# A change to a kernel

A Trainium2 kernel in Tile for eight cores. Each change is traced through the code before it is run; then its result is given, and at the end why.

## The inputs

From the reference program:

~~~python
D_MODEL = 1024
BATCH = 1
SEQ = 1024
DEPTH = 2
N_META = 16
BLOCK = 128
MLA_HEADS = 4
Q_LORA = 256
KV_LORA = 256
QK_NOPE = 128
QK_ROPE = 64
QK_HEAD = QK_NOPE + QK_ROPE
V_HEAD = 128
MLA_WIDTH = MLA_HEADS * V_HEAD
RET_HEADS = 4
RET_HEAD = 128
RET_WIDTH = RET_HEADS * RET_HEAD
MIX_WIDTH = MLA_WIDTH + RET_WIDTH
IN_SIZES = (Q_LORA, KV_LORA, QK_ROPE, RET_WIDTH, RET_WIDTH, RET_WIDTH, RET_WIDTH)
N_IN = sum(IN_SIZES)
D_FF = -(-(8 * D_MODEL) // (3 * 256)) * 256
ROPE_BASE = 10000.0
EPS = 1e-6
NEG_INF = -1e30
kernel_name = "hybrid_mla_retention_swiglu"
_drawn_inputs = setup_float32
def setup_float32(seed: int = 0) -> dict:
    key = jax.random.key(0)
    ks = jax.random.split(key, 20)
    def w(k, shape, fan_in):
        return jax.random.normal(k, shape, jnp.float32) * fan_in ** -0.5
    def gain(k, shape):
        return 1.0 + 0.02 * jax.random.normal(k, shape, jnp.float32)
    return {
        "x": jax.random.normal(ks[0], (BATCH, SEQ, D_MODEL), jnp.float32),
        "meta_tokens": jax.random.normal(ks[1], (N_META, D_MODEL), jnp.float32),
        "attn_norm_g": gain(ks[2], (DEPTH, D_MODEL)),
        "w_in": w(ks[3], (DEPTH, D_MODEL, N_IN), D_MODEL),
        "q_a_norm_g": gain(ks[4], (DEPTH, Q_LORA)),
        "w_q_b": w(ks[5], (DEPTH, Q_LORA, MLA_HEADS * QK_HEAD), Q_LORA),
        "kv_a_norm_g": gain(ks[6], (DEPTH, KV_LORA)),
        "w_kv_b": w(ks[7], (DEPTH, KV_LORA, MLA_HEADS * (QK_NOPE + V_HEAD)), KV_LORA),
        "q_norm_g": gain(ks[8], (DEPTH, QK_HEAD)),
        "k_norm_g": gain(ks[9], (DEPTH, QK_HEAD)),
        "mla_out_norm_g": gain(ks[10], (DEPTH, MLA_WIDTH)),
        "ret_norm_g": gain(ks[11], (DEPTH, RET_WIDTH)),
        "ret_norm_b": 0.02 * jax.random.normal(ks[12], (DEPTH, RET_WIDTH), jnp.float32),
        "w_out": w(ks[13], (DEPTH, MIX_WIDTH, D_MODEL), MIX_WIDTH),
        "ffn_norm_g": gain(ks[14], (DEPTH, D_MODEL)),
        "w_gate_up": w(ks[15], (DEPTH, D_MODEL, 2 * D_FF), D_MODEL),
        "w_down": w(ks[16], (DEPTH, D_FF, D_MODEL), D_FF),
    }
def setup_float32(seed=0):
    import zlib
    import numpy as np
    out = dict(_drawn_inputs(seed))
    spreads = {}
    factors = {'q_a_norm_g': 4.605,
     'q_norm_g': 4.995,
     'k_norm_g': 4.458,
     'mla_out_norm_g': 3.331,
     'ret_norm_g': 6.061,
     'ret_norm_b': 5.621,
     'ffn_norm_g': 3.393}
    for name, (base, spread) in spreads.items():
        noise = np.random.default_rng([zlib.crc32(name.encode()), seed]).standard_normal(out[name].shape)
        drawn = base * np.exp(spread * noise) if base else spread * noise
        out[name] = __import__('jax').numpy.asarray(drawn.astype(out[name].dtype))
    for name, factor in factors.items():
        out[name] = (out[name] * factor).astype(out[name].dtype)
    return out
def setup_inputs():
    return {k: jnp.asarray(v).astype(jnp.bfloat16) for k, v in setup_float32(0).items()}
~~~

## The kernel

This version passes the check below. Parts that the changes do not touch are left out, as marked.

~~~python
import ml_dtypes
import numpy as np
import concourse.bass as bass
import concourse.tile as tile
from concourse import mybir
from concourse.replica_groups import get_hbm_peer
F32 = mybir.dt.float32
BF = mybir.dt.bfloat16
FH = mybir.dt.float16
ACT = mybir.ActivationFunctionType
ALU = mybir.AluOpType
AX = mybir.AxisListType
ALL = ("core_a", "core_b", "hbm")
GROUPS = [list(range(8))]
T = 130
EPS = 1e-6
NEG = -1e30
def input_shard_spec():
    return {"x": (None, ALL, None), "meta_tokens": (ALL, None)}
def host_tables():
    gam = 1.0 - 2.0 ** (-5.0 - np.arange(4, dtype=np.float64))
    lg = np.log(gam)
    idx = np.arange(128, dtype=np.float64)
    ks = 128.0 ** -0.5
    t = {}
    rope = np.zeros((8, 128, 4, T), np.float32)
    mask = np.zeros((8, 128, 1024), np.float32)
    coef = np.zeros((8, 128, 40), np.float32)
    mmask = np.full((8, 128, 64), NEG, np.float32)
    mdec = np.zeros((8, 128, 64), np.float32)
    def ang(dim, pos):
        inv = (10000.0 ** (-np.arange(0, dim, 2, dtype=np.float32) / np.float32(dim))).astype(np.float32)
        return (pos.astype(np.float32)[:, None] * inv[None, :]).astype(np.float32)
    for c in range(8):
# ... lines 35 to 37 left out
        rope[c, :, 0] = np.tile(np.cos(am).T, (4, 1))
        rope[c, :, 1] = np.tile(np.sin(am).T, (4, 1))
        rope[c, :, 2] = np.tile(np.cos(ar).T, (2, 1))
        rope[c, :, 3] = np.tile(np.sin(ar).T, (2, 1))
# ... lines 42 to 48 left out
        for h in range(4):
            for i in range(2):
                n = 2 * c + i
                mmask[c, h * 32 + 2:h * 32 + 32] = 0.0
                for k in range(n + 1):
                    mmask[c, h * 32 + i, h * 16 + k] = 0.0
                    mdec[c, h * 32 + i, h * 16 + k] = np.exp((n - 15) * lg[h])
    t["rope"] = rope.reshape(8 * 128, 4 * T)
    t["mask"] = mask.reshape(8 * 128, 1024).astype(ml_dtypes.bfloat16)
    zeta = np.stack([np.exp((127 - idx) * lg[h]) * ks for h in range(4)], 1)
# ... lines 59 to 67 left out
    def rot(D, n):
        m = np.zeros((128, 128))
        for b in range(n):
            for i in range(D // 2):
                m[b * D + i, b * D + i + D // 2] = -1.0
                m[b * D + i + D // 2, b * D + i] = 1.0
        return m
# ... lines 75 to 88 left out
def kernel(tc, ins, outs):
    nc = tc.nc
    V, S, G, P, SY = nc.vector, nc.scalar, nc.gpsimd, nc.tensor, nc.sync
# ... lines 92 to 96 left out
    with ExitStack() as st:
# ... lines 98 to 101 left out
        def mm(shape=(128, 512), dt=F32, n=None):
            return pp.tile(list(shape), dt, name="mm", tag="mm", bufs=8)
        SH = {"kh16": ("x16", 2), "rv16": ("x16", 2), "qh16": ("x16", 2), "rk_": ("rn", 1), "rqn": ("rn", 1), "sqn": ("sqn", 1),
              "sqn2": ("sqn", 1), "xt": ("b2k", 2), "mt": ("b2k", 2), "sq": ("b2k", 2), "om": ("b2k", 2), "hT": ("hg", 1), "identf": ("tt", 1), "onm": ("onm", 1), "on": ("on", 4),
              "sS0": ("aa", 1), "sS1": ("hg", 1)}
        def act(name, shape, dt, bufs=1):
            tag, bufs = SH.get(name, (name, bufs))
            return ap_.tile(list(shape), dt, name=name, tag=tag, bufs=bufs)
        def bc(ap, shape):
            return ap.to_broadcast(list(shape))
        st.enter_context(tc.manual_schedule(engines={mybir.EngineType.PE, mybir.EngineType.Activation, mybir.EngineType.DVE, mybir.EngineType.SP, mybir.EngineType.Pool}))
        ones = cp.tile([128, 768], BF, name="ones")
# ... lines 114 to 116 left out
        dum = cp.tile([128, 512], BF, name="dum")
        V.memset(dum[:], 0.0)
        epsc = cp.tile([128, 2], F32, name="epsc")
        V.memset(epsc[:, 0:1], EPS)
        V.memset(epsc[:, 1:2], 192 * EPS)
        def warm(n):
            pw = mm([128, 512])
            for i in range(n):
                P.matmul(pw[:], dum[:, 0:128], dum[:], start=True, stop=True)
        ga1 = cp.tile([16, 128], BF, name="ga1")
# ... lines 127 to 130 left out
        rope = cp.tile([128, 4, T], F32, name="rope")
        G.dma_start(out=rope[:].rearrange("p a t -> p (a t)"), in_=tabs["rope"][bass.ds(pid * 128, 128), :])
        ga2 = cp.tile([12, 256], BF, name="ga2")
        V.memset(ga2[:], 0.0)
        gb = cp.tile([40, 128], BF, name="gb")
# ... lines 136 to 138 left out
        mats = cp.tile([128, 640], FH, name="mats")
        S.dma_start(out=mats[:], in_=tabs["mats"][:, :])
        pc = cp.tile([128, 172], F32, name="pc")
        G.dma_start(out=pc[:], in_=tabs["percore"][bass.ds(pid * 128, 128), :])
        mask = cp.tile([128, 1024], BF, name="mask")
        G.dma_start(out=mask[:], in_=tabs["mask"][bass.ds(pid * 128, 128), :])
        S.dma_start(out=ga2[4:8, 0:128], in_=ins["q_a_norm_g"].rearrange("l (k p) -> (l k) p", p=128))
        S.dma_start(out=ga2[10:12, 0:192], in_=ins["q_norm_g"][:, :])
        cst = cp.tile([128, 1536], FH, name="cst")
# ... lines 148 to 161 left out
        qrz = cp.tile([128, 4, T], FH, name="qrz")
        V.memset(qrz[:], 0.0)
        pmz2 = cp.tile([128, 2, 128], FH, name="pmz2")
        V.memset(pmz2[:], 0.0)
        qmz = cp.tile([128, 3, 4, 32], FH, name="qmz")
        V.memset(qmz[:], 0.0)
        sz = cp.tile([128, 2, 128], FH, name="sz")
        V.memset(sz[:], 0.0)
        mallv = cp.tile([128, 512], FH, name="mallv")
        G.memset(mallv[:], 0.0)
        diag = cp.tile([128, 32, 128], FH, name="diag")
        def gains(nm, g_, n, w_=1):
            gf = cp.tile([128, w_, n], F32, name=nm + "f")
            pg = mm([128, w_, n], BF)
            for i in range(w_):
                P.transpose(pg[:, i], g_[:, 128 * i:128 * i + 128], identb[0:n, 0:n])
            V.tensor_copy(out=gf[:], in_=pg[:])
            return gf[:].rearrange("p w n -> p (w n)")
        for c in range(8):
            G.tensor_tensor(diag[:, 4 * c:4 * c + 4, :], bc(mats[:, 0:128].unsqueeze(1), [128, 4, 128]),
                            bc(pc[:, 4 * c:4 * c + 4].unsqueeze(2), [128, 4, 128]), op=ALU.mult)
        h = cp.tile([128, 8, T], F32, name="h")
        warm(5)
# ... lines 185 to 190 left out
        V.tensor_copy(out=h[:, 0:4, 0:128], in_=pst[0][:])
        S.copy(h[:, 4:8, 0:128], pst[1][:])
        V.tensor_copy(out=h[:, :, 128:130], in_=psm[:])
        GN = gains("ga1", ga1, 16)
        def ring(name, shape, tag="ring", bufs=7):
            return wp.tile(list(shape), BF, name=name, tag=tag, bufs=bufs)
        queue = []
        def wdma(out, in_, after=None):
            d = SY.dma_start(out=out, in_=in_)
            queue.append(d)
            if after is not None:
                tc.add_manual_dep(d.ins, after.ins.name, mybir.DependencyInfo(mybir.DependencyClass.Sync, mybir.DependencyReason.DATA),
                                  reason="behind the exchange")
            if len(queue) > 3:
                tc.add_manual_dep(d.ins, queue[-4].ins.name, mybir.DependencyInfo(mybir.DependencyClass.Sync, mybir.DependencyReason.DATA),
                                  reason="bounded queue")
        def wload(l):
            w = {"late": [], "later": []}
            win = ins["w_in"][l].rearrange("(k p) n -> p k n", p=128)
            wa = wp.tile([128, 8, 576], BF, name="wa", tag="wa", bufs=1)
            wdma(wa[:, :, 256:576], win[:, :, 256:576])
            wkv = wp.tile([128, 2, 1024], BF, name="wkv", tag="wkv", bufs=1)
            wdma(wkv[:], ins["w_kv_b"][l].rearrange("(k p) n -> p k n", p=128))
            wdma(wa[:, :, 0:256], win[:, :, 0:256])
            wq = wp.tile([128, 2, 768], BF, name="wq", tag="wq", bufs=1)
            w["a"], w["kv"], w["q"] = wa, wkv, wq
            for i, nm in ((1, "rk"), (2, "rv"), (0, "rq"), (3, "rg")):
                t = ring("w" + nm, [128, 8, 512])
                w[nm] = t
                def rload(k, after=None, t=t, i=i):
                    wdma(t[:, k:k + 4], win[:, k:k + 4, 576 + 512 * i:1088 + 512 * i], after)
                if l == 0 and nm != "rk":
                    w["late"] += [lambda after=None, f=rload: f(0, after), lambda after=None, f=rload: f(4, after)]
                    if nm == "rq":
                        w["late"].append(lambda after=None: wdma(cst[:], tabs["cst"][:, :]))
                else:
                    rload(0)
                    rload(4)
# ... lines 229 to 234 left out
            for i in range(2):
# ... lines 236 to 238 left out
                for k in (0, 2):
                    f = lambda after=None, t=t, k=k, kk=kk: wdma(t[:, k:k + 2], wo[:, kk + k:kk + k + 2, :], after)
                    if l == 0:
                        w["later"].append(f)
                    else:
                        f()
            return w
        def fload(l, w, after):
            tags = {"g5": ("kt", 1), "g6": ("vu", 2), "g7": ("vu", 2), "d4": ("kt", 1)}
            wg = ins["w_gate_up"][l].rearrange("(k p) n -> p k n", p=128)
            if l == 0:
                tags = {"g5": ("kt", 1), "d1": ("vu", 2), "d2": ("vu", 2)}
                for i in range(6):
                    n = 256 if i < 5 else 128
                    t = ring("wg%d" % i, [128, 8, 512], *tags.get("g%d" % i, ("ring", 7)))
                    wdma(t[:, :, 0:n], wg[:, :, bass.ds(half + 256 * i, n)], after if i == 0 else None)
                    wdma(t[:, :, 256:256 + n], wg[:, :, bass.ds(half + (2816 + 256 * i), n)])
                    w["g%d" % i] = t
                for i in range(3):
                    t = ring("wd%d" % i, [128, 4, 1024], *tags.get("d%d" % i, ("ring", 7)))
                    for k in range(0, 4 if i < 2 else 3, 2):
                        n = 2 if i < 2 or k == 0 else 1
                        wdma(t[:, k:k + n, :], ins["w_down"][l, bass.ds(half + 128 * (4 * i + k), 128 * n), :].rearrange("(k p) n -> p k n", p=128))
                    w["d%d" % i] = t
                return
            for i in range(11):
                t = ring("wg%d" % i, [128, 8, 512], *tags.get("g%d" % i, ("ring", 7)))
                wdma(t[:, :, 0:256], wg[:, :, 256 * i:256 * i + 256], after if i == 0 else None)
                wdma(t[:, :, 256:512], wg[:, :, 2816 + 256 * i:2816 + 256 * i + 256])
                w["g%d" % i] = t
            wd = ins["w_down"][l].rearrange("(k p) n -> p k n", p=128)
            for i in range(6):
                n = 4 if i < 5 else 2
                if l == 1:
                    t = ring("wd%d" % i, [128, 16, 256], *tags.get("d%d" % i, ("ring", 7)))
# ... lines 274 to 283 left out
        def powm(o, i, eps):
            S.activation(o, i, ACT.Ln, bias=epsc[:, 0:1] if eps == EPS else epsc[:, 1:2])
            S.activation(o, o, ACT.Exp, scale=-0.5)
        GRP = ((0, 3), (3, 3), (6, 2))
        class Norm:
            def __init__(self, gain, TT):
                self.gain, self.TT = gain, TT
                self.hg = act("hg", [128, 8, T], F32)
                self.sq = act("sq", [128, 8, T], BF)
                self.ps = None
            def feed(self, a, n):
                S.activation(self.sq[:, a:a + n, 0:self.TT], h[:, a:a + n, 0:self.TT], ACT.Square)
            def sums(self, a, n):
                if self.ps is None:
                    self.ps = mm([128, T])
                for k in range(a, a + n):
                    P.matmul(self.ps[:, 0:self.TT], o1024, self.sq[:, k, 0:self.TT], start=k == 0, stop=k == 7)
            def scale(self, a, n, eng):
                eng.tensor_tensor(self.hg[:, a:a + n, 0:self.TT], h[:, a:a + n, 0:self.TT],
                                bc(self.gain[:, a:a + n].unsqueeze(2), [128, n, self.TT]), op=ALU.mult)
            def finish(self):
                TT = self.TT
                warm(4)
                hn = act("hn", [128, 8, T], FH)
                rs = act("rs", [128, T], F32)
                powm(rs[:, 0:TT], self.ps[:, 0:TT], EPS)
                for a in range(0, 6, 2):
                    V.tensor_tensor(hn[:, a:a + 2, 0:TT], self.hg[:, a:a + 2, 0:TT],
                                    bc(rs[:, 0:TT].unsqueeze(1), [128, 2, TT]), op=ALU.mult)
                for k in (6, 7):
                    V.scalar_tensor_tensor(hn[:, k, 0:TT], h[:, k, 0:TT], self.gain[:, k:k + 1], rs[:, 0:TT], op0=ALU.mult, op1=ALU.mult)
                return hn
        def lin(ps, w, c0, n, src, t0, t1):
            for k in range(8):
                P.matmul(ps, w[:, k, c0:c0 + n], src[:, k, t0:t1], start=k == 0, stop=k == 7)
        na = Norm(GN[:, 0:8], T)
        w = wload(0)
# ... lines 321 to 326 left out
        for l in range(2):
            first = l == 0
            TQ = T if first else 128
            hn = na.finish()
            KT = wp.tile([128, 2, 8, 3, T], FH, name="KT", tag="kt", bufs=1)
            VA = wp.tile([128, 8, 512], FH, name="VA", tag="vu", bufs=2)
            UA = wp.tile([128, 8, 528], FH, name="UA", tag="vu", bufs=2)
            ko, qo = off["k_norm_g"], off["q_norm_g"]
            go, bo = off["ret_norm_g"] + 4 * l, off["ret_norm_b"] + 4 * l
            def two(t, j, TT):
                if isinstance(t, list):
                    return t[j][:, :, 0:TT]
                return t[:, j, 0:2 * T].rearrange("p (a t) -> p a t", a=2)[:, :, 0:TT]
            def linear(w_, nm_, TT, js, pb):
                for j in js:
                    for i in range(2):
                        lin(two(pb, j, TT)[:, i], w_[nm_], 256 * j + 128 * i, 128, hn, 0, TT)
# ... lines 344 to 371 left out
            if first:
                V.tensor_copy(out=ga2[:, 192:256], in_=ga2[:, 128:192])
                GA = gains("ga2", ga2, 12, 2)
# ... lines 375 to 389 left out
            for i in range(2):
                V.tensor_tensor(kr[:, i, :], prd[:, i, :], rope[:, i, :], op=ALU.mult)
            V.tensor_tensor(krr[:], kr[:, 0, :], kr[:, 1, :], op=ALU.add)
            prk = [mm([128, 2, T])]
            if first:
                warm(2)
            else:
                linear(w, "rk", T, (0,), prk)
            pss2 = mm([128, T])
# ... lines 399 to 419 left out
            def q_sum():
                for j in range(2):
                    psq = mm([128, 2, T])
                    for i in range(2):
                        P.matmul(psq[:, i, 0:TQ], o1, sqn2[:, 2 * j + i, 0:TQ], start=True, stop=False)
                        P.matmul(psq[:, i, 0:TQ], opar[i], sqr[:, j, 0:TQ], start=False, stop=True)
                    powm(rqn[:, 2 * j:2 * j + 2, 0:TQ], psq[:, :, 0:TQ], 192 * EPS)
            def q_rope():
                prt = mm([128, 2, T])
                for j in range(2):
                    P.matmul(prt[:, j, 0:TQ], r64T, qr16[:, j, 0:TQ], start=True, stop=True)
                t1 = act("t1", [128, 2, T], F32, bufs=2)
                t2 = act("t2", [128, 2, T], F32, bufs=2)
                V.tensor_tensor(t1[:, :, 0:TQ], qr16[:, :, 0:TQ], bc(rope[:, 0:1, 0:TQ], [128, 2, TQ]), op=ALU.mult)
                V.tensor_tensor(t2[:, :, 0:TQ], prt[:, :, 0:TQ], bc(rope[:, 1:2, 0:TQ], [128, 2, TQ]), op=ALU.mult)
                V.tensor_tensor(t1[:, :, 0:TQ], t1[:, :, 0:TQ], t2[:, :, 0:TQ], op=ALU.add)
                return t1
            def q_norm(j, t1):
                V.scalar_tensor_tensor(qn[:, 2 * j:2 * j + 2, 0:TQ], two(pq, j, TQ), GA[:, qo + l:qo + l + 1],
                                       rqn[:, 2 * j:2 * j + 2, 0:TQ], op0=ALU.mult, op1=ALU.mult)
                for p_ in range(2):
                    sl = slice(64 * p_, 64 * p_ + 64)
                    V.tensor_tensor(qrz[sl, 2 * j + p_, 0:TQ], t1[sl, j, 0:TQ], rqn[sl, 2 * j + p_, 0:TQ], op=ALU.mult)
            pk = [mm([128, 2, T]), mm([128, 2, T])]
            for j in range(2):
# ... lines 445 to 453 left out
            for j in range(2):
# ... lines 455 to 461 left out
                for p_ in range(2):
                    sl = slice(64 * p_, 64 * p_ + 64)
                    klast = V.tensor_tensor(ksend[sl, j, 2, :], krr[sl, :], rk_[sl, 2 * j + p_, :], op=ALU.mult)
            if first:
                q_lin()
                warm(2)
                qt = q_rope()
                warm(2)
            S.copy(vsend[:], pv[:])
            pvm = mm([2, 512])
            for k in range(2):
                P.matmul(pvm[:], ckn[:, k, 128:130], wv[:, k, :, 128:256], start=k == 0, stop=k == 1)
            S.copy(mvsend[:], pvm[:])
            with tc.collective(replica_groups=GROUPS, shared_outs=[KT[:], VA[:], mallv[:]], sems=4, stream="kv") as cc:
                inc = []
                for j in range(2):
                    inc.append(cc.remote_dma_broadcast_einops(KT[:, j].rearrange("p r a t -> p r (a t)"),
                                                              ksend[:, j].rearrange("p a t -> p (a t)"),
                                                              remote_sem=cc.sems[j], repeat="R p f -> S p R f"))
                i3 = cc.remote_dma_broadcast_einops(mallv[0:16, :], mvsend[:], remote_sem=cc.sems[3], repeat="R p f -> S (R p) f")
                inc.append(cc.remote_dma_broadcast_einops(VA[:], vsend[:], remote_sem=cc.sems[2], repeat="R p f -> S p R f"))
                for j in range(2):
                    cc.wait_inc(cc.sems[j], inc[j], acquire=[KT[:, j]])
                cc.wait_inc(cc.sems[3], i3, acquire=[mallv[:]])
                cc.wait_inc(cc.sems[2], inc[2], acquire=[VA[:]])
            for i, f in enumerate(w["late"]):
                f(klast if i == 1 else None)
            def rk_lin(j):
                if j or first:
                    while len(prk) <= j:
                        prk.append(mm([128, 2, T]))
                    linear(w, "rk", T, (j,), prk)
            def rk_copy(j):
                S.copy(kh16[:, 2 * j:2 * j + 2, :], two(prk, j, T))
            def rot(src, j, TT):
                pr = mm([128, 2, T])
                for i in range(2):
                    P.matmul(pr[:, i, 0:TT], r128T, src[:, 2 * j + i, 0:TT], start=True, stop=True)
                return pr
            def rk_rope(j):
                pr = rot(kh16, j, T)
                t1 = act("t1", [128, 2, T], F32, bufs=2)
                t2 = act("t2", [128, 2, T], F32, bufs=2)
                V.tensor_tensor(t1[:], two(prk, j, T), bc(rope[:, 2:3, :], [128, 2, T]), op=ALU.mult)
                V.tensor_tensor(t2[:], pr[:], bc(rope[:, 3:4, :], [128, 2, T]), op=ALU.mult)
                V.tensor_tensor(kh[:, 2 * j:2 * j + 2, :], t1[:], t2[:], op=ALU.add)
            def rv_lin(j):
                pv_ = mm([128, 2, T])
                for i in range(2):
                    lin(pv_[:, i], w["rv"], 256 * j + 128 * i, 128, hn, 0, T)
                S.copy(rv16[:, 2 * j:2 * j + 2, :], pv_[:])
            usend = act("usend", [128, 528], FH)
            kz = act("kz", [128, 4, 128], FH)
            rv = act("rv", [128, 4, 128], FH)
            def u_k():
                pkt = mm([128, 4, 128], FH)
                for i in range(4):
                    P.transpose(pkt[:, i, :], kh[:, i, 0:128], ident)
                V.tensor_tensor(kz[:], pkt[:], bc(zeta.unsqueeze(2), [128, 4, 128]), op=ALU.mult)
            def u_v():
                pv2 = mm([128, 4, 128], FH)
                for i in range(4):
                    P.transpose(pv2[:, i, :], rv16[:, i, 0:128], ident)
                S.copy(rv[:], pv2[:])
                G.tensor_tensor(usend[:, 512:520].rearrange("p (h t) -> p h t", h=4), kh[:, :, 128:130],
                                mzeta.rearrange("p (h t) -> p h t", h=4), op=ALU.mult)
                G.tensor_copy(out=usend[:, 520:528].rearrange("p (h t) -> p h t", h=4), in_=rv16[:, :, 128:130])
            def u_send():
                pu = mm([128, 4, 128])
                for i in range(4):
                    P.matmul(pu[:, i, :], kz[:, i, :], rv[:, i, :], start=True, stop=True)
                ucp = S.copy(usend[:, 0:512], pu[:].rearrange("p a f -> p (a f)"))
                with tc.collective(replica_groups=GROUPS, shared_outs=[UA[:]], sems=1, stream="u") as cc:
                    i2 = cc.remote_dma_broadcast_einops(UA[:], usend[:], remote_sem=cc.sems[0], repeat="R p f -> S p R f")
                    cc.wait_inc(cc.sems[0], i2, acquire=[UA[:]])
                for i, f in enumerate(w["later"]):
                    f(ucp if i == 0 else None)
                fload(l, w, None if first else ucp)
            qh16 = act("qh16", [128, 4, T], FH)
            qx = act("qx", [128, 4, 128], FH)
            sg = act("sg", [128, 4, T], F32)
            sgb = act("sgb", [128, 4, T], F32)
            srt = act("srt", [128, 4, 128], FH)
            def rq_lin(j):
                ps = mm([128, 2, T])
                for i in range(2):
                    lin(ps[:, i, 0:TQ], w["rq"], 256 * j + 128 * i, 128, hn, 0, TQ)
                S.copy(qh16[:, 2 * j:2 * j + 2, 0:TQ], ps[:, :, 0:TQ])
            def rq_rot(j):
                pr = rot(qh16, j, TQ)
                t1 = act("t1", [128, 2, T], F32, bufs=2)
                t2 = act("t2", [128, 2, T], F32, bufs=2)
                (V if first else G).tensor_tensor(t1[:, :, 0:TQ], qh16[:, 2 * j:2 * j + 2, 0:TQ], bc(rope[:, 2:3, 0:TQ], [128, 2, TQ]), op=ALU.mult)
                V.tensor_tensor(t2[:, :, 0:TQ], pr[:, :, 0:TQ], bc(rope[:, 3:4, 0:TQ], [128, 2, TQ]), op=ALU.mult)
                V.tensor_tensor(qh[:, 2 * j:2 * j + 2, 0:TQ], t1[:, :, 0:TQ], t2[:, :, 0:TQ], op=ALU.add)
                G.tensor_tensor(qx[:, 2 * j:2 * j + 2], qh[:, 2 * j:2 * j + 2, 0:128], xi.rearrange("p (h t) -> p h t", h=4)[:, 2 * j:2 * j + 2],
                                op=ALU.mult)
            def rg_lin(j):
                ps = mm([128, 2, T])
                for i in range(2):
                    lin(ps[:, i, 0:TQ], w["rg"], 256 * j + 128 * i, 128, hn, 0, TQ)
                return lambda: V.tensor_scalar(sg[:, 2 * j:2 * j + 2, 0:TQ], ps[:, :, 0:TQ], -40.0, None, op0=ALU.max)
            def silu_gate(j):
                th = act("th", [128, 2, T], F32, bufs=2)
                sj = sg[:, 2 * j:2 * j + 2, 0:TQ]
                S.activation(th[:, :, 0:TQ], sj, ACT.Exp, scale=-1.0)
                S.activation(th[:, :, 0:TQ], th[:, :, 0:TQ], ACT.Ln, bias=1.0)
                S.activation(th[:, :, 0:TQ], th[:, :, 0:TQ], ACT.Exp, scale=-1.0)
                G.tensor_tensor(sj, th[:, :, 0:TQ], sj, op=ALU.mult)
                G.tensor_tensor(sgb[:, 2 * j:2 * j + 2, 0:TQ], sj, bc(GB[:, bo + 2 * j:bo + 2 * j + 2].unsqueeze(2), [128, 2, TQ]), op=ALU.mult)
                G.tensor_tensor(sj, sj, bc(GB[:, go + 2 * j:go + 2 * j + 2].unsqueeze(2), [128, 2, TQ]), op=ALU.mult)
            def inner():
                psr = mm([128, 4, 128])
                for i in range(4):
                    P.matmul(psr[:, i, :], kh[:, i, 0:128], qh[:, i, 0:128], start=True, stop=True)
                V.tensor_tensor(srt[:], psr[:], dec.rearrange("p (h t) -> p h t", h=4), op=ALU.mult)
            sc = float(192.0 ** 0.5)
            mo = off["mla_out_norm_g"] + 4 * l
            mx = act("mx", [128, 4], F32)
            smm = act("smm", [128, 4, 16], F32)
            nb = act("nb", [128, 4], F32)
            ssum = act("ssum", [128, 8], F32)
            oss = act("oss", [128, 8], F32)
            y = act("y", [128, 8, T], FH)
            hd = {}
            def metascores(j):
                psm_ = mm([128, 2, 16])
                for i in range(2):
                    hh = 2 * j + i
                    P.matmul(psm_[:, i, :], qn[:, hh, 0:128], KT[:, j, :, i, 128:130], start=True, stop=False)
                    P.matmul(psm_[:, i, :], qrz[:, hh, 0:128], KT[:, j, :, 2, 128:130], start=False, stop=True)
                V.tensor_reduce(mx[:, 2 * j:2 * j + 2], psm_[:], axis=AX.X, op=ALU.max)
                S.copy(smm[:, 2 * j:2 * j + 2], psm_[:])
            def scores(hh):
                mh = act("mh", [128, 2], F32, bufs=2)
                sS = act("sS%d" % (hh % 2), [128, 1024], F32)
                for a in range(2):
                    pS = mm([128, 512])
                    P.matmul(pS[:], qn[:, hh, 0:128], KT[:, hh // 2, 4 * a:4 * a + 4, hh % 2, 0:128], start=True, stop=False)
                    P.matmul(pS[:], qrz[:, hh, 0:128], KT[:, hh // 2, 4 * a:4 * a + 4, 2, 0:128], start=False, stop=True)
                    V.tensor_tensor_reduce(out=sS[:, 512 * a:512 * a + 512], in0=pS[:], in1=mask[:, 512 * a:512 * a + 512], scale=1.0,
                                           scalar=mx[:, hh:hh + 1], op0=ALU.add, op1=ALU.max, accum_out=mh[:, a:a + 1])
                V.tensor_scalar(nb[:, hh:hh + 1], mh[:, 1:2], mh[:, 0:1], -sc, op0=ALU.max, op1=ALU.mult)
                hd["S", hh] = sS
            def probs(hh):
                pr_ = act("pr_", [128, 1024], FH, bufs=2)
                S.activation(pr_[:], hd["S", hh][:], ACT.Exp, bias=nb[:, hh:hh + 1], scale=sc, accum_out=ssum[:, hh:hh + 1])
                S.activation(pmz2[:, hh % 2, 0:16], smm[:, hh, :], ACT.Exp, bias=nb[:, hh:hh + 1], scale=sc, accum_out=ssum[:, 4 + hh:5 + hh])
                s_ = ssum[:, hh:hh + 1]
                hd["P", hh] = pr_
            def turn(hh):
                pT = mm([128, 8, 128], FH)
                for i in range(8):
                    P.transpose(pT[:, i, :], hd["P", hh][:, 128 * i:128 * i + 128], ident)
                pX = mm([128, 128], FH)
                P.transpose(pX[:], pmz2[:, hh % 2, :], ident)
                pt = act("pt", [128, 8, 128], FH, bufs=2)
                V.tensor_copy(out=pt[:], in_=pT[:])
                ptm = act("ptm", [128, 128], FH, bufs=2)
                V.tensor_copy(out=ptm[:], in_=pX[:])
                hd["T", hh] = (pt, ptm)
            def values(hh):
                pt, ptm = hd["T", hh]
                hd["O", hh] = mm([128, 128])
                po = hd["O", hh][:]
                P.matmul(po, ptm[:], mallv[:, 128 * hh:128 * hh + 128], start=True, stop=False)
                for i in range(8):
                    P.matmul(po, pt[:, i, :], VA[:, i, 128 * hh:128 * hh + 128], start=False, stop=i == 7)
            def rms_rows(po_, l2, ss, nm):
                junk = act("osq", [128, 128], BF)
                S.activation(junk[:], po_, ACT.Square, scale=128.0 ** -0.5, accum_out=ss)
                S.activation(ss, ss, ACT.Ln, bias=l2)
                S.activation(ss, ss, ACT.Exp, scale=-0.5)
                o = act(nm, [128, 128], FH, bufs=2)
                S.activation(o[:], po_, ACT.Copy, scale=ss)
                return o
            def on_a(hh):
                s_ = ssum[:, hh:hh + 1]
                V.tensor_tensor(s_, s_, ssum[:, 4 + hh:5 + hh], op=ALU.add)
                V.tensor_scalar(oss[:, 4 + hh:5 + hh], s_, s_, EPS, op0=ALU.mult, op1=ALU.mult)
                hd["N", hh] = rms_rows(hd["O", hh][:], oss[:, 4 + hh:5 + hh], oss[:, hh:hh + 1], "on")
            def yout(hh):
                pY = mm([128, 128], FH)
                P.transpose(pY[:], hd["N", hh][:], ident)
                S.activation(y[:, hh, 0:128], pY[:], ACT.Copy, scale=GB[:, mo + hh:mo + hh + 1])
            def stack(src, nm, n=128):
                ps = mm([128, 128])
                for hh in range(4):
                    P.matmul(ps[:], reph[0:n, 128 * hh:128 * hh + 128], src[0:n, 128 * hh:128 * hh + 128], start=hh == 0, stop=hh == 3)
                b = act(nm, [128, 128], FH)
                V.tensor_copy(out=b[:], in_=ps[:])
                return b
            def gnorm(po_, nh, nm):
# ... lines 655 to 661 left out
                def done():
                    V.scalar_tensor_tensor(mv[:, 0:nh, 0], mv[:, 0:nh, 0], -1.0, mv[:, 0:nh, 1], op0=ALU.mult, op1=ALU.mult)
                    o = act(nm, [128, 4, 128], FH)
                    for i in range(nh):
                        if i % 2 == 0:
                            V.tensor_scalar(o[:, i, :], po_[:, i, :], mv[:, i, 1:2], mv[:, i, 0:1], op0=ALU.mult, op1=ALU.add)
                        else:
                            S.activation(o[:, i, :], po_[:, i, :], ACT.Identity, scale=mv[:, i, 1:2], bias=mv[:, i, 0:1])
                    return o
                return done
            def metatok():
                um = act("um", [128, 2, 4, 16], FH)
                for i in range(2):
                    G.tensor_copy(out=um[:, i].rearrange("p h (r t) -> p h r t", r=8),
                                  in_=UA[:, :, 512 + 8 * i:520 + 8 * i].rearrange("p r (h t) -> p h r t", h=4))
                hd["um"] = um
            def metaturn():
                um = hd["um"]
                pmt = mm([16, 8, 128], FH)
                for i in range(8):
                    P.transpose(pmt[:, i, :], um[:, i // 4, i % 4, :], ident)
                return pmt
            def metacopy(pmt):
                kvm = act("kvm", [16, 8, 128], FH)
                V.tensor_copy(out=kvm[:], in_=pmt[:])
                hd["kvm"] = kvm
            def metastate():
                kvm = hd["kvm"]
                pu0 = mm([128, 4, 128])
                for i in range(4):
                    P.matmul(pu0[:, i, :], kvm[:, i, :], kvm[:, 4 + i, :], start=True, stop=True)
                u0 = act("u0", [128, 4, 128], FH)
                S.copy(u0[:], pu0[:])
                return u0
            def state_a(i0, i1):
                if i0 == 0:
                    hd["st"] = mm([128, 4, 128])
                for i in range(i0, i1):
                    for c in range(7):
                        P.matmul(hd["st"][:, i, :], diag[:, 4 * c + 4 + i, :], UA[:, c, 128 * i:128 * i + 128], start=i == 0 and c == 0, stop=False)
            def state_b(u0):
                for i in range(4):
                    P.matmul(hd["st"][:, i, :], diag[:, i, :], u0[:, i, :], start=False, stop=i == 3)
                sst = act("sst", [128, 4, 128], FH)
                S.copy(sst[:, 0:2], hd["st"][:, 0:2])
                V.tensor_copy(out=sst[:, 2:4], in_=hd["st"][:, 2:4])
                return sst
            def cross(sst):
                por = mm([128, 4, 128])
                for i in range(4):
                    P.matmul(por[:, i, :], srt[:, i, :], rv[:, i, :], start=True, stop=False)
                    P.matmul(por[:, i, :], qx[:, i, :], sst[:, i, :], start=False, stop=True)
                return gnorm(por, 4, "orn")
            def yret(orn):
                prT = mm([128, 4, 128], FH)
                tt = act("tt", [128, 4, 128], F32)
                for i in range(4):
                    P.transpose(prT[:, i, :], orn[:, i, :], ident)
                V.tensor_tensor(tt[:], prT[:], sg[:, :, 0:128], op=ALU.mult)
                V.tensor_tensor(y[:, 4:8, 0:128], tt[:], sgb[:, :, 0:128], op=ALU.add)
            def mq_q():
                for i, src in enumerate((qn, qrz)):
                    G.tensor_copy(out=qmz[:, i, :, 0:2], in_=src[:, :, 128:130])
            def mq_scores():
                qm = [qmz[:, i].rearrange("p h i -> p (h i)") for i in range(2)]
                pm_ = mm([128, 4, 16])
                for hh in range(4):
                    P.matmul(pm_[:, hh, :], qm[0], KT[:, hh // 2, :, hh % 2, 128:130], start=True, stop=False)
                    P.matmul(pm_[:, hh, :], qm[1], KT[:, hh // 2, :, 2, 128:130], start=False, stop=True)
                smq = act("smq", [128, 64], F32)
                mq = act("mq", [128, 2], F32)
                V.tensor_tensor(smq[:], pm_[:].rearrange("p h k -> p (h k)"), mmask, op=ALU.add)
                V.tensor_reduce(mq[:, 0:1], smq[:], axis=AX.X, op=ALU.max)
                V.tensor_scalar(mq[:, 1:2], mq[:, 0:1], -sc, None, op0=ALU.mult)
                sume = act("sume", [128, 3], F32)
                S.activation(sz[:, 0, 0:64], smq[:], ACT.Exp, bias=mq[:, 1:2], scale=sc, accum_out=sume[:, 0:1])
                V.tensor_scalar(sume[:, 1:2], sume[:, 0:1], sume[:, 0:1], EPS, op0=ALU.mult, op1=ALU.mult)
                hd["sume"] = sume
            def mq_mla():
                vst = stack(mallv, "vst")
                pzt = mm([128, 128], FH)
                P.transpose(pzt[:], sz[:, 0, :], ident)
                szt = act("szt", [128, 128], FH, bufs=2)
                V.tensor_copy(out=szt[:], in_=pzt[:])
                hd["mq"] = szt, vst
            def mq_mla_o():
                szt, vst = hd["mq"]
                pom = mm([128, 128])
                P.matmul(pom[:], szt[:], vst[:], start=True, stop=True)
                sume = hd["sume"]
                hd["onm"] = rms_rows(pom[:], sume[:, 1:2], sume[:, 2:3], "onm")
            def mq_mla_y():
                pmT = mm([128, 128], FH)
                P.transpose(pmT[:], hd["onm"][:], ident)
                v0 = pmT[:].rearrange("p (h i) -> p h i", h=4)
                V.tensor_tensor(y[:, 0:4, 128:130], v0[:, :, 0:2], bc(GB[:, mo:mo + 4].unsqueeze(2), [128, 4, 2]), op=ALU.mult)
            def mq_k():
                G.tensor_copy(out=qmz[:, 2, :, 0:2], in_=qh[:, :, 128:130])
            def mq_ret():
                prm = mm([128, 64])
                P.matmul(prm[:], qmz[:, 2].rearrange("p h i -> p (h i)"), hd["um"][:, 0].rearrange("p h k -> p (h k)"), start=True, stop=True)
                V.tensor_tensor(sz[:, 1, 0:64], prm[:], mdec, op=ALU.mult)
                hd["rst"] = stack(hd["kvm"][:, 4:8].rearrange("p a f -> p (a f)"), "rst", 16)
            def mq_ret_t():
                pzt = mm([128, 128], FH)
                P.transpose(pzt[:], sz[:, 1, :], ident)
                szt = act("szt", [128, 128], FH, bufs=2)
                V.tensor_copy(out=szt[:], in_=pzt[:])
                hd["mr"] = szt
            def mq_ret_o():
                pom = mm([128, 1, 128])
                P.matmul(pom[:, 0, :], hd["mr"][:], hd["rst"][:], start=True, stop=True)
                return gnorm(pom, 1, "orm")
            def mq_ret_y(orm):
                pmT = mm([128, 128], FH)
                P.transpose(pmT[:], orm[:, 0, :], ident)
                v1 = pmT[:].rearrange("p (h i) -> p h i", h=4)
                tm = act("tm", [128, 4, 2], F32)
                V.tensor_tensor(tm[:], v1[:, :, 0:2], sg[:, :, 128:130], op=ALU.mult)
                V.tensor_tensor(y[:, 4:8, 128:130], tm[:], sgb[:, :, 128:130], op=ALU.add)
            def acc3():
                return [mm([128, 3, T]) for g in range(3)]
            pg3 = []
            ko = (0, 1, 2, 3, 4, 5, 6, 7)
            def wout(ks, gs=(0, 1, 2)):
                if not pg3:
                    pg3.extend(acc3())
                for g in gs:
                    o0, n = GRP[g]
                    for k in ks:
                        for i in range(n):
                            oc = o0 + i
                            wt = w["o%d" % (k // 4)][:, k % 4]
                            P.matmul(pg3[g][:, i, 0:TQ], wt[:, 128 * oc:128 * oc + 128], y[:, k, 0:TQ], start=k == ko[0] and i == 0,
                                     stop=k == ko[-1] and i == n - 1)
            if first:
                q_sum()
                rk_lin(0)
                q_norm(0, qt)
                rk_copy(0)
                rk_lin(1)
                q_norm(1, qt)
                rk_copy(1)
                rk_rope(0)
                rk_rope(1)
                mq_q()
                GB = gains("gb", gb, 40)
                warm(4)
            else:
                q_lin()
                rk_lin(1)
                qt = q_rope()
                for j in range(2):
                    rk_copy(j)
                for j in range(2):
                    rk_rope(j)
                q_sum()
                rv_lin(0)
                q_norm(0, qt)
                q_norm(1, qt)
                rv_lin(1)
                u_k()
                u_v()
                rq_lin(0)
                u_send()
                rq_lin(1)
                rq_rot(0)
                rq_rot(1)
                rg_lin(0)()
                metatok()
                silu_gate(0)
            metascores(0)
            scores(0)
            scores(1)
            probs(0)
            metascores(1)
            if first:
                scores(2)
                probs(1)
                u_k()
                rv_lin(0)
                turn(0)
                rv_lin(1)
                scores(3)
                u_v()
                values(0)
                probs(2)
                u_send()
                turn(1)
                probs(3)
                on_a(0)
                rq_lin(0)
                turn(2)
                values(1)
                on_a(1)
                rq_lin(1)
                rq_rot(0)
                metatok()
                turn(3)
                values(2)
                on_a(2)
                g0 = rg_lin(0)
                rq_rot(1)
                mq_k()
                pmt = metaturn()
                mq_scores()
                metacopy(pmt)
                g0()
                values(3)
                u0 = metastate()
                on_a(3)
                silu_gate(0)
                g1 = rg_lin(1)
                inner()
                state_a(0, 4)
                g1()
                mq_mla()
                mq_ret()
                yout(0)
                silu_gate(1)
                sst = state_b(u0)
                mq_mla_o()
                mq_ret_t()
                yout(1)
                gn = cross(sst)
                yout(2)
                gm = mq_ret_o()
                mq_mla_y()
                yout(3)
                wout((0, 1))
                orn = gn()
                orm = gm()
                wout((2,))
                yret(orn)
                wout((3,))
                mq_ret_y(orm)
            else:
                pmt = metaturn()
                metacopy(pmt)
                scores(2)
                probs(1)
                u0 = metastate()
                turn(0)
                scores(3)
                state_a(0, 4)
                values(0)
                probs(2)
                sst = state_b(u0)
                inner()
                g1 = rg_lin(1)
                turn(1)
                probs(3)
                gn = cross(sst)
                on_a(0)
                values(1)
                turn(2)
                g1()
                silu_gate(1)
                on_a(1)
                turn(3)
                values(2)
                orn = gn()
                on_a(2)
                yout(0)
                values(3)
                yret(orn)
                yout(1)
                on_a(3)
                wout((0, 1))
                yout(2)
                yout(3)
                wout((2, 3))
            warm(3)
            nf = Norm(GB[:, off["ffn_norm_g"] + 8 * l:off["ffn_norm_g"] + 8 * l + 8], TQ)
            warm(2)
            for g, (o0, n) in enumerate(GRP):
                wout((4, 5, 6, 7), (g,))
                V.tensor_tensor(h[:, o0:o0 + n, 0:TQ], h[:, o0:o0 + n, 0:TQ], pg3[g][:, 0:n, 0:TQ], op=ALU.add)
                nf.feed(o0, n)
                if g < 2:
                    nf.scale(o0, n, (G, V)[g])
            warm(3)
            for o0, n in GRP:
                nf.sums(o0, n)
            hf = nf.finish()
            aa = act("aa", [128, 22, T], BF)
            def gate_up(src, i, c0, n):
                pg = mm([128, 2, T])
                pu_ = mm([128, 2, T])
                for j in range(n):
                    lin(pg[:, j, 0:TQ], w["g%d" % i], 128 * j, 128, src, 0, TQ)
                for j in range(n):
                    lin(pu_[:, j, 0:TQ], w["g%d" % i], 256 + 128 * j, 128, src, 0, TQ)
                th = act("th", [128, 2, T], F32, bufs=2)
                S.activation(th[:, 0:n, 0:TQ], pg[:, 0:n, 0:TQ], ACT.Tanh, scale=0.5)
                tg = act("tg", [128, 2, T], F32, bufs=2)
                V.scalar_tensor_tensor(tg[:, 0:n, 0:TQ], th[:, 0:n, 0:TQ], 1.0, pg[:, 0:n, 0:TQ], op0=ALU.add, op1=ALU.mult)
                V.tensor_tensor(aa[:, c0:c0 + n, 0:TQ], pu_[:, 0:n, 0:TQ], tg[:, 0:n, 0:TQ], op=ALU.mult)
            if not first:
                for i in range(11):
                    gate_up(hf, i, 2 * i, 2)
                break
            def to_peer(pairs, stream):
                with tc.collective(replica_groups=GROUPS, shared_outs=[o for o, i_ in pairs], sems=len(pairs), stream=stream) as cc:
                    for arm in tc.SwitchCoreId([mybir.EngineType.Pool], n=128):
                        to = get_hbm_peer(arm.pa)
                        for q, (o, i_) in enumerate(pairs):
                            cc.remote_dma(o, i_, remote_sem=cc.sems[q], pid=to.peer_pid, routing_id=to.peer_routing_id,
                                          dma_engine_mask=to.peer_dma_mask)
                    for q, (o, i_) in enumerate(pairs):
                        cc.wait_inc(cc.sems[q], 16, acquire=[o])
            hfp = act("hfp", [128, 8, T], FH)
            yrecv = act("yrecv", [128, 8, T], FH)
            to_peer([(hfp[:], hf[:])], "p")
            for src, c0 in ((hf, 0), (hfp, 11)):
                for i in range(3):
                    gate_up(src, i, c0 + 2 * i, 2)
            for i in range(3, 6):
                for src, c0 in ((hfp, 11), (hf, 0)):
                    gate_up(src, i, c0 + 2 * i, 2 if i < 5 else 1)
            S.preload_act_table_set("natural_log_exp_and_others")
            w2 = wload(1)
            def down(acc, g, c0):
                o0, n = GRP[g]
                for k in range(11):
                    for i in range(n):
                        P.matmul(acc[g][:, i, :], w["d%d" % (k // 4)][:, k % 4, 128 * (o0 + i):128 * (o0 + i) + 128], aa[:, c0 + k, :],
                                 start=k == 0 and i == 0, stop=k == 10 and i == n - 1)
            ysend = act("y", [128, 8, T], FH)
            pgp = acc3()
            for g, (o0, n) in enumerate(GRP):
                down(pgp, g, 11)
                V.tensor_scalar(ysend[:, o0:o0 + n, :], pgp[g][:, 0:n, :], 0.5, None, op0=ALU.mult)
            to_peer([(yrecv[:, o0:o0 + n, :], ysend[:, o0:o0 + n, :]) for o0, n in GRP], "q")
            na = Norm(GN[:, 8:16], T)
            pgo = acc3()
            for g, (o0, n) in enumerate(GRP):
                down(pgo, g, 0)
                V.tensor_tensor(h[:, o0:o0 + n, :], h[:, o0:o0 + n, :], yrecv[:, o0:o0 + n, :], op=ALU.add)
                V.scalar_tensor_tensor(h[:, o0:o0 + n, :], pgo[g][:, 0:n, :], 0.5, h[:, o0:o0 + n, :], op0=ALU.mult, op1=ALU.add)
                na.feed(o0, n)
                if g < 2:
                    na.scale(o0, n, (G, V)[g])
                if g:
                    na.sums(*GRP[g - 1])
            warm(3)
            na.sums(*GRP[2])
            w = w2
        identf = act("identf", [128, 128], F32)
        V.tensor_copy(out=identf[:], in_=identb)
# ... lines 1012 to 1017 left out
        ev = [wp.tile([128, 2, 8, 256], BF, name="ev0", tag="wa", bufs=1), wp.tile([128, 2, 8, 256], BF, name="ev1", tag="vu", bufs=2)]
# ... lines 1019 to 1035 left out
~~~

## The check

Each version is built for the chip and then run in the instruction-level simulator with its race detector on. The run must end, and the outputs must be finite and agree with the reference within bounds. A version can fail by a data race, a semaphore race, a deadlock, NaN or inf, wrong values, a read of memory that it has not written, or a refusal by the build. The simulator fills memory that was never written with NaN and refuses most reads of bytes that still belong to an earlier tile. Tile gives a tile its slot at its first write; tiles of one tag take their slots in the order in which the code first writes them, while other ready work may be reordered; a deadlock over slots is found when the kernel is built. The race detector takes semaphore waits and drains, with what follows from them, as order. Queue order serves between TensorE's matmuls and transposes, except in the row-tile case below; on another engine it does not order a compute instruction's write after an earlier compute instruction's read, whatever the distance. It also counts as data races, when nothing orders them, two engines on one PSUM bank and 32-partition quadrant, reads included; two matmuls from different row tiles of one tiling mode into one bank and quadrant; and two Pool instructions in which different Q7 cores both read or both write the same 16 partitions, the cores being counted from each operand's start partition. A wait on an engine's compute instruction covers its earlier compute instructions. Most reads of SBUF or PSUM bytes last written under another tensor's name are refused, padding included.

## Change 1, to the kernel above

~~~diff
--- before.py
+++ after.py
@@ -551,7 +551,7 @@
                 pr = rot(qh16, j, TQ)
                 t1 = act("t1", [128, 2, T], F32, bufs=2)
                 t2 = act("t2", [128, 2, T], F32, bufs=2)
-                (V if first else G).tensor_tensor(t1[:, :, 0:TQ], qh16[:, 2 * j:2 * j + 2, 0:TQ], bc(rope[:, 2:3, 0:TQ], [128, 2, TQ]), op=ALU.mult)
+                V.tensor_tensor(t1[:, :, 0:TQ], qh16[:, 2 * j:2 * j + 2, 0:TQ], bc(rope[:, 2:3, 0:TQ], [128, 2, TQ]), op=ALU.mult)
                 V.tensor_tensor(t2[:, :, 0:TQ], pr[:, :, 0:TQ], bc(rope[:, 3:4, 0:TQ], [128, 2, TQ]), op=ALU.mult)
                 V.tensor_tensor(qh[:, 2 * j:2 * j + 2, 0:TQ], t1[:, :, 0:TQ], t2[:, :, 0:TQ], op=ALU.add)
                 G.tensor_tensor(qx[:, 2 * j:2 * j + 2], qh[:, 2 * j:2 * j + 2, 0:128], xi.rearrange("p (h t) -> p h t", h=4)[:, 2 * j:2 * j + 2],
@@ -861,64 +861,64 @@
                 values(2)
                 on_a(2)
                 g0 = rg_lin(0)
+                pmt = metaturn()
                 rq_rot(1)
                 mq_k()
-                pmt = metaturn()
-                mq_scores()
                 metacopy(pmt)
                 g0()
                 values(3)
                 u0 = metastate()
-                on_a(3)
+                mq_scores()
+                inner()
+                state_a(0, 4)
                 silu_gate(0)
                 g1 = rg_lin(1)
-                inner()
-                state_a(0, 4)
+                sst = state_b(u0)
+                on_a(3)
+                mq_mla()
                 g1()
-                mq_mla()
+                gn = cross(sst)
+                silu_gate(1)
+                yout(0)
                 mq_ret()
-                yout(0)
-                silu_gate(1)
-                sst = state_b(u0)
                 mq_mla_o()
+                yout(1)
+                orn = gn()
+                yout(2)
                 mq_ret_t()
-                yout(1)
-                gn = cross(sst)
-                yout(2)
+                yout(3)
+                wout((0,))
                 gm = mq_ret_o()
                 mq_mla_y()
-                yout(3)
-                wout((0, 1))
-                orn = gn()
+                wout((1,))
+                yret(orn)
                 orm = gm()
-                wout((2,))
-                yret(orn)
-                wout((3,))
+                wout((2, 3))
                 mq_ret_y(orm)
             else:
                 pmt = metaturn()
                 metacopy(pmt)
                 scores(2)
                 probs(1)
+                g1 = rg_lin(1)
                 u0 = metastate()
                 turn(0)
                 scores(3)
+                probs(2)
+                turn(1)
                 state_a(0, 4)
                 values(0)
-                probs(2)
+                probs(3)
                 sst = state_b(u0)
                 inner()
-                g1 = rg_lin(1)
-                turn(1)
-                probs(3)
+                g1()
+                turn(2)
                 gn = cross(sst)
                 on_a(0)
                 values(1)
-                turn(2)
-                g1()
                 silu_gate(1)
+                turn(3)
                 on_a(1)
-                turn(3)
                 values(2)
                 orn = gn()
                 on_a(2)
~~~

### Trace

1. Hunks in order.
 - rq_rot: the `t1` product moves to `V` for both layers (SBUF `t1`, `qh16`, `rope`).
 - First branch: metaturn rises above rq_rot(1). mq_scores, inner, state_a, state_b and on_a(3) are reordered. mq_mla and cross move around g1. mq_ret comes before mq_mla_o, and gn() moves up. `wout((0, 1))` splits into `wout((0,))` before mq_mla_y and `wout((1,))` after it; yret then moves up, and the last parts become `wout((2, 3))`. Touched: tag "mm" (8 banks), `y`, `sz`, `hd`, `szt`.
 - Else branch: rg_lin(1), probs(2), turn(1), probs(3), g1, turn(2) and turn(3) move. Touched: tags `pr_` (2), `pt`/`ptm` (2), `pmz2`, "mm".

2. rq_rot on V: can the Vector engine take these operands? `qh16` is FP16 in SBUF, `rope` is F32 in SBUF, and `t1` is F32 in SBUF. All start at partition 0, so the two inputs share a quadrant. Legal; Tile orders the add on `t1`.

3. First branch, producers before consumers.
 - metaturn reads `hd["um"]`, set by the earlier metatok().
 - mq_k reads `qh[:, :, 128:130]` after both rq_rot calls.
 - metastate follows metacopy.
 - cross reads `srt` (inner), `qx` (rq_rot) and `sst` (state_b), all earlier.
 - mq_ret reads `hd["kvm"]` and `qmz[:, 2]`, both set.
 - mq_mla_o reads `hd["mq"]` and `hd["sume"]` after mq_mla and mq_scores.
 - mq_ret_o reads `hd["mr"]` and `hd["rst"]` after mq_ret_t and mq_ret.
 - yret needs `sg` and `sgb` for both j; silu_gate(1) precedes it, and g1() precedes silu_gate(1).
 Each name is set before use.

4. Bank count in the first branch. From values(3): O3, pu0, pm_, psr, st and g1's ps make six at most before on_a(3) drops O3. mq_mla adds two, giving at most eight even with nothing released. Later por lives until gn(), before pg3 opens. At `wout((0,))` three banks go to pg3, then mq_ret_o's pom, pmT and prT: six. Slots come from a free pool, and each short-lived tile is read by a queued V or S instruction that waits on nothing later. No slot cycle. Part of gnorm is left out (lines 655 to 661); at most one extra set of its statistics is live, fewer than before.

5. Does each wout read only written columns of `y`? In the first layer `TQ = T if first else 128`, so TQ is 130. wout's moving operand is `y[:, k, 0:TQ]`, that is columns 0 to 129. yout(hh) writes only `y[:, hh, 0:128]`. Columns 128:130 of heads 0 to 3 come only from mq_mla_y: `V.tensor_tensor(y[:, 0:4, 128:130], ...)`.

6. Order in the new code: `yout(3)`, `wout((0,))`, `gm = mq_ret_o()`, `mq_mla_y()`, `wout((1,))`. For k=0, the eight output chunks (3+3+2 over three groups) all read `y[:, 0, 128:130]` before mq_mla_y is even traced. Could Tile move the read later? Dependencies come from access history, so the read precedes the write in program order and mq_mla_y's write waits for it as a write after read. The old text called mq_mla_y before `wout((0, 1))`.

7. What is in those bytes? `y = act("y", ...)` at l=0 is the first tile of tag "y" in the printed lines; `ysend` takes the tag later. No memset of `y` is printed. So two columns on 128 partitions were never written and hold the NaN fill. The product enters pg3 columns 128:130, then `h[:, o0:o0 + n, 0:TQ]`, and layer 1's meta keys would carry it on. The read itself is the first event.

8. wout((1,)) follows mq_mla_y, and k=2,3 are clean too. k=4..7 run after yret and mq_ret_y, which fill all 130 columns.

9. Else branch: probs(2) takes the `pr_` slot of probs(0), freed by turn(0), earlier. probs(3) takes that of probs(1), freed by turn(1), earlier. turn(2) needs `pt` of values(0), and turn(3) that of values(1); both come earlier. pmz2 halves are likewise transposed before rewriting. TQ is 128, so no meta columns are read. g1's bank held longer leaves room.

10. Weighing: one fault, certain on every schedule. `wout((0,))` is expected to read `y[:, 0, 128:130]` before any write; the NaN that follows is its consequence. The forecast is a read of never-written memory, with NaN as the nearest alternative label.

Verdict before the run: it reads memory that it has not written, or goes out of bounds (chance of passing: 3 in 100).

### Result

The version read memory that it had not written, or went out of bounds.

~~~text
concourse.bass_interp.WorkerFailure: Worker process crashed during simulation: 1 (exit code 1), 2 (exit code 1), 3 (exit code 1), 4 (exit code 1), 5 (exit code 1), 6 (exit code 1), 7 (exit code 1), 8 (exit code 1)
Worker 1 raised RuntimeError: Attempt to read data for sbuf tensor y_451 (id: 82) accessed memory that's partially uninitialized
(The other workers' errors are in this exception's `raised`, and on stderr.)
~~~

## Why change 1 failed

Another version passed the same check. Against the failing version:

~~~diff
--- before.py
+++ after.py
@@ -886,11 +886,10 @@
                 orn = gn()
                 yout(2)
                 mq_ret_t()
+                mq_mla_y()
                 yout(3)
-                wout((0,))
                 gm = mq_ret_o()
-                mq_mla_y()
-                wout((1,))
+                wout((0, 1))
                 yret(orn)
                 orm = gm()
                 wout((2, 3))
~~~

The message names a read of the sbuf tensor `y_451` that is partially uninitialized. In the first layer `TQ = T if first else 128` makes TQ 130, and `wout` feeds `y[:, k, 0:TQ]` to the matmul, so `wout((0,))` reads columns 0 to 129 of slice 0.

`yout(0)` writes only `y[:, hh, 0:128]`. Columns 128 and 129 of slices 0 to 3 come solely from `mq_mla_y`, through `V.tensor_tensor(y[:, 0:4, 128:130], ...)`. In the failing order `wout((0,))` stands before `mq_mla_y()`. Tile takes dependencies from the program order of accesses, so the later write has to wait for the read and cannot supply it. Two columns of the operand still hold the fill. The message names the tensor, not the instruction, but in the printed lines only `wout` reads `y`, and `wout((0,))` is its only call that comes before a writer of the columns it reads.

The repair moves `mq_mla_y()` up, behind `mq_ret_t()`, and replaces the two calls by `wout((0, 1))` behind it. That is a cure, since every column is now written before it is read.

The rule is the checker's, refusing reads of unwritten memory. By the code a chip would be harmed too: stale bytes would enter `pg3` columns 128:130 and from there `h`, the residual of the meta tokens. Not run.

The trace in hindsight. The forecast was right. Steps 5 and 6 decided it: `wout` reads 130 columns, `yout` fills 128, and `mq_mla_y` is called after `wout((0,))`.

Step 1 is wrong in one detail, that the `t1` product moves to `V` "for both layers": by `(V if first else G)` the first layer already ran it there, so only the second layer's moves.

Step 4 counts its eight banks only from `values(3)` on; `pmt` and the `ps` of g0 are older, so "even with nothing released" says too much. The claim that the readers of short-lived tiles wait "on nothing later" was partly a guess, since gnorm lines are left out. The conclusion stands: the version reached the simulator, so the build had found no deadlock over slots.

The result settles the read before write. By itself it leaves open the else branch of step 9; the passing version, which keeps that branch unchanged, bears that step out.

To carry over. When a consumer such as `wout` is split and moved up among its producers, check the full column range it reads in each layer against every writer, including the small one that fills the last two columns.
